# A change to a kernel

A Trainium2 kernel in Tile. Each change is traced through the code before it is run; then its result is given, and at the end why.

## The inputs

From the reference program:

~~~python
D_MODEL = 2048
BATCH = 1
SEQ = 512
DEPTH = 1
PLE_DIM = 256
RMS_EPS = 1e-6
N_HEADS = 16
QK_NOPE_DIM = 128
QK_ROPE_DIM = 64
V_HEAD_DIM = 128
QK_HEAD_DIM = QK_NOPE_DIM + QK_ROPE_DIM
Q_LORA_RANK = 768
KV_LORA_RANK = 512
ROPE_THETA = 10000.0
Q_BLOCK = 128
D_RNN = D_MODEL
RNN_BLOCKS = 16
RNN_BLOCK_DIM = D_RNN // RNN_BLOCKS
CONV_WIDTH = 4
LRU_C = 8.0
PEER_HEADS = 8
N_KEYS = 128
N_EXPERTS = N_KEYS * N_KEYS
PEER_QUERY_DIM = 256
PEER_HALF = PEER_QUERY_DIM // 2
PEER_TOPK = 16
PEER_CHUNK = 128
IN_SPLITS = (Q_LORA_RANK, KV_LORA_RANK, QK_ROPE_DIM, D_RNN, D_RNN, D_MODEL, D_MODEL)
IN_WIDTH = Q_LORA_RANK + KV_LORA_RANK + QK_ROPE_DIM + 2 * D_RNN + 2 * D_MODEL
kernel_name = 'hybrid_mla_rglru_peer_block'
~~~

The reference program's inputs, by name, type and shape:

~~~text
x: float32 [1, 512, 2048]
p: float32 [1, 1, 512, 256]
attn_norm: float32 [1, 2048]
w_in: float32 [1, 2048, 9536]
b_gate: float32 [1, 4096]
q_norm: float32 [1, 768]
w_uq: float32 [1, 768, 3072]
kv_norm: float32 [1, 512]
w_ukv: float32 [1, 512, 4096]
w_attn_o: float32 [1, 2048, 2048]
conv_w: float32 [1, 4, 2048]
conv_b: float32 [1, 2048]
w_rg_a: float32 [1, 16, 128, 128]
b_rg_a: float32 [1, 16, 128]
w_rg_x: float32 [1, 16, 128, 128]
b_rg_x: float32 [1, 16, 128]
lru_lambda: float32 [1, 2048]
w_rnn_o: float32 [1, 2048, 2048]
w_out: float32 [1, 2048, 2048]
ffn_norm: float32 [1, 2048]
w_peer_q: float32 [1, 2048, 2048]
peer_subkeys: float32 [1, 8, 2, 128, 128]
peer_u: float32 [1, 16384, 2048]
peer_v: float32 [1, 16384, 2048]
ple_norm: float32 [1, 2048]
w_ple_gate: float32 [1, 2048, 2048]
w_ple_proj: float32 [1, 256, 2048]
final_norm: float32 [2048]
~~~

## The kernel

This version passes the check below. Parts that the changes do not touch are left out, as marked.

~~~python
from collections import deque
import numpy as np
import concourse.bass as bass
from concourse import mybir
F32 = mybir.dt.float32
F32R = mybir.dt.float32r
I32 = mybir.dt.int32
U32 = mybir.dt.uint32
BF16 = mybir.dt.bfloat16
AF = mybir.ActivationFunctionType
OP = mybir.AluOpType
AX = mybir.AxisListType
PSUM = bass.MemoryType.PSUM
DRAM = bass.MemoryType.DRAM
T = 512
D = 2048
NB = 4
KD = D // 128
H = 16
EPS = 1e-6
NEG = -1.0e30
EX = 32
NR = 128 // EX
T0 = 128 + EX
TD = T - T0
EG = 8
NG = 128 // EG
NC = 2048 // EG // 128
TG = 32
NI = 64
GS = 32
YS = -1
HT = 256
NROW = 3
BG_Q = 8.5
BG_U = (5.2, 3.2, 4.2)
BG_V = 3.2
BG_E = (1.2, 2.0)
_COLS = {}
_off = 0
for _n, _k in (("attn_norm", 16), ("b_gate", 32), ("q_norm", 6), ("kv_norm", 4), ("conv_w", 64), ("conv_b", 16),
               ("b_rg_a", 16), ("b_rg_x", 16), ("lru_lambda", 16), ("ffn_norm", 16), ("ple_norm", 16),
               ("final_norm", 16)):
    _COLS[_n] = (_off, _k)
    _off += _k
NVEC = _off
def body(tc, A, dbg=None):
    nc = tc.nc
    with (
        tc.tile_pool(name="const", bufs=1) as cp,
        tc.tile_pool(name="gran", bufs=16) as gp,
        tc.tile_pool(name="wts", bufs=2) as wp,
        tc.tile_pool(name="work", bufs=2) as kp,
        tc.tile_pool(name="psum", bufs=2, space=PSUM) as pp,
        tc.tile_pool(name="scratch", bufs=1, space=DRAM) as dp,
        tc.manual_schedule(),
    ):
        Block(tc, A, dbg, cp, gp, wp, kp, pp, dp).run()
class Block:
    def __init__(self, tc, A, dbg, cp, gp, wp, kp, pp, dp):
        self.tc, self.nc, self.A, self.dbg = tc, tc.nc, A, dbg
        self.cp, self.gp, self.wp, self.kp, self.pp, self.dp = cp, gp, wp, kp, pp, dp
        self.bg = deque()
        self.late = deque()
        self.credit = 0.0
        self.attn = deque()
        self.steps = 0.0
        self.later = []
    def gran(self, name, shape=(128, 4, T), dt=F32):
        return self.gp.tile(list(shape), dt, name=name, tag="g8")
    def work(self, name, shape=(128, T), dt=F32):
        return self.kp.tile(list(shape), dt, name=name, tag="w2", bufs=13)
    def small(self, name, shape, dt=F32, bufs=1):
        return self.kp.tile(list(shape), dt, name=name, tag=name, bufs=bufs)
    def const(self, name, shape, dt=F32):
        return self.cp.tile(list(shape), dt, name=name)
    def bank(self, name):
        return self.pp.tile([128, T], F32, name=name, tag=name, bufs={"acc": 3, "sc": 2, "tr": 2, "sm": 1}[name])
    def dram(self, name, shape):
        return self.dp.tile(list(shape), F32, name=name)
    def dump(self, name, ap):
        if self.dbg is not None and name in self.dbg:
            self.nc.sync.dma_start(self.dbg[name], ap)
    def col(self, name, k):
        return self.vec[:, _COLS[name][0] + k:_COLS[name][0] + k + 1]
    def split(self, hi, lo, src):
        self.nc.scalar.activation(hi, src, AF.Copy)
        self.nc.vector.tensor_tensor(lo, src, hi.bitcast(F32), OP.subtract)
    def split_gain(self, hi, lo, src, g):
        self.nc.scalar.activation(hi, src, AF.Copy, scale=g)
        self.nc.vector.scalar_tensor_tensor(lo, src, g, hi.bitcast(F32), op0=OP.mult, op1=OP.subtract)
    def mm3(self, ps, pairs):
        for o, a, b, st, sp in mm_list(ps, pairs):
            self.nc.tensor.matmul(o, a, b, start=st, stop=sp)
    def square_sum(self, acc, src, first, eng=None):
        nc = self.nc
        if first:
            nc.scalar.activation(acc, src, AF.Square)
        else:
            sq = self.work("sq")
            nc.scalar.activation(sq, src, AF.Square)
            (eng or nc.vector).tensor_tensor(acc, acc, sq, OP.add)
    def rstd(self, out, acc, dim, nb=NB):
        nc = self.nc
        ps = self.bank("sm")
        accs = acc if isinstance(acc, list) else [acc]
        for tb in range(nb):
            for i, a in enumerate(accs):
                nc.tensor.matmul(ps[:, tb:tb + 1], a[:, tb * 128:(tb + 1) * 128], self.ones[:, 0:1], start=i == 0,
                                 stop=i == len(accs) - 1)
        v = self.small("rv", (128, NB))[:, :nb]
        nc.vector.tensor_scalar(v, ps[:, 0:nb], 1.0 / dim, EPS, OP.mult, OP.add)
        r = self.small("rr", (128, NB))[:, :nb]
        nc.gpsimd.tensor_tensor(r, v, self.mhalf[:, :nb], OP.pow)
        yield 1.0
        dg = self.work("diag", (128, nb, 128))
        for tb in range(nb):
            nc.vector.tensor_scalar(dg[:, tb], self.ident, r[:, tb:tb + 1], None, op0=OP.mult)
        yield 1.0
        ps = self.bank("sm")
        for tb in range(nb):
            nc.tensor.matmul(ps[:, tb * 128:(tb + 1) * 128], self.ones, dg[:, tb], start=True, stop=True)
        R = self.work("R", (128, nb * 128))
        nc.scalar.activation(R, ps[:, :nb * 128], AF.Copy)
        out.append(R)
        yield 1.0
    def background(self, us):
        self.credit = min(self.credit + us, 4.0) if self.bg or self.late else 0.0
        while (self.bg or self.late) and self.credit > 0.0:
            queue = self.bg or self.late
            try:
                self.credit -= next(queue[0])
            except StopIteration:
                queue.popleft()
    def drain(self, flush=True):
        if self.dbg is not None:
            print("drain", [getattr(b, "__name__", b) for b in self.bg], len(self.later))
        while self.bg or self.late or (flush and self.later):
            if flush:
                due, self.later = self.later, []
                for x in due:
                    x[1]()
            self.credit = 0.0
            self.background(4.0)
    def defer(self, quarters, fn):
        self.later.append([quarters, fn])
    def quarter(self, us, rate):
        self.background(us)
        self.steps = self.steps + rate if self.attn else 0.0
        while self.attn and self.steps >= 1.0:
            self.steps -= 1.0
            for h in list(self.attn)[:2]:
                if h[0] == 0 and h is not self.attn[0] and self.attn[0][0] < 6:
                    break
                h[0] += 1
# ... lines 156 to 163 left out
    def load(self, un):
        n = un.get("n", 2048)
        if un.get("ahead"):
            un["raw"] = self.gran("wraw", (128, 2048))
        else:
            un["raw"] = self.wp.tile([128, 2048], F32, name="wraw", tag="wraw")[:, :n]
        self.nc.sync.dma_start(un["raw"], un["w"])
    def split_hi(self, un):
        n = un.get("n", 2048)
        un["hi"] = self.wp.tile([128, 2048], F32R, name="whi", tag="whi")[:, :n]
        un["lo"] = self.wp.tile([128, 2048], F32R, name="wlo", tag="wlo")[:, :n]
        self.nc.scalar.activation(un["hi"], un["raw"], AF.Copy)
    def split_lo(self, un):
        n = un.get("n", 2048)
        c = int(n * un.get("pool", 0.3))
        for eng, x in ((self.nc.gpsimd, slice(0, c)), (self.nc.vector, slice(c, n))):
            if x.stop > x.start:
                eng.tensor_tensor(un["lo"][:, x], un["raw"][:, x], un["hi"][:, x].bitcast(F32), OP.subtract)
    def run_units(self, units):
        nc = self.nc
        n, asked = len(units), 2
        for u, un in enumerate(units):
            if u > 0 and "post" in units[u - 1]:
                units[u - 1]["post"]()
            if "start" in un:
                un["start"]()
            while asked < n and asked <= u + 2 + units[asked].get("ahead", 0) and not un.get("late"):
                self.load(units[asked])
                asked += 1
            parts = un["mms"](un["hi"], un["lo"])
            for s in range(4):
                for o, a, b, st, sp in parts[s]:
# ... lines 196 to 201 left out
                if s == 2 and un.get("late"):
                    self.load(units[asked])
                    asked += 1
                if "step" in un:
                    un["step"](s)
                self.quarter(un.get("bg", 6.0) / 4.0, un.get("rate", 1.0))
        if "post" in units[-1]:
            units[-1]["post"]()
    def proj_unit(self, w, src, post, K=KD, n=T, bank="acc", **kw):
        hold = {}
        def mms(hi, lo):
            ps = hold["ps"] = self.bank(bank)
            wk = kcols(hi, lo, K)
            return chunks(mm_list(ps[:, :n], [(wk[k], src(k)) for k in range(K)]))
        return dict(w=w, mms=mms, post=lambda: post(hold["ps"]), **kw)
    def run(self):
        nc, A = self.nc, self.A
# ... lines 219 to 242 left out
        self.split_lo(units[0])
        units[1]["pool"] = 0
        self.zh, self.zl = [], []
        accs = [self.work("ssum"), self.work("ssum")]
        for g in range(4):
# ... lines 248 to 254 left out
            for x in {0: (0,), 1: (), 2: (1,), 3: (2, 3)}[g]:
                for j in range(4):
# ... lines 257 to 261 left out
                    else:
                        nc.scalar.activation(sq, xg[x][:, j], AF.Square)
                    if not new:
                        eng.tensor_tensor(acc, acc, sq, OP.add)
        nc.vector.tensor_copy(self.ident_r, itmp)
# ... lines 267 to 278 left out
        self.defer(7, first)
        self.defer(14, lambda: self.bg.append(self.softplus()))
        self.run_units(units)
        for _ in self.final(0):
            pass
    def zsrc(self, k):
        return self.zh[k // 4][:, k % 4], self.zl[k // 4][:, k % 4]
# ... lines 286 to 309 left out
        nc, A = self.nc, self.A
# ... lines 311 to 322 left out
        def tables():
            self.rope_g = self.gran("rope_g", (128, 2, T))
            nc.sync.dma_start(self.rope_g[:, 0], A["rope_c"])
            nc.sync.dma_start(self.rope_g[:, 1], A["rope_s"])
            self.lat = [self.gran("lat", dt=F32R) for _ in range(5)]
# ... lines 328 to 331 left out
    def xr_unit(self, grp, g, j):
        nc, A = self.nc, self.A
        m = 4 * g + j
        def post(ps):
# ... lines 336 to 348 left out
            def gates():
                gl = self.work("ghl", (128, 2, 256), F32R)
                self.split(gl[:, 0], gl[:, 1], graw)
                self.defer(1, lambda: products(gl))
            def products(gl):
                for q, (dst, b) in enumerate((("rg", "b_rg_a"), ("ig", "b_rg_x"))):
                    pg = self.bank("tr")
                    qs = slice(q * 128, (q + 1) * 128)
                    self.mm3(pg, [((gl[:, 0, qs], gl[:, 1, qs]), (xh, xl))])
                    nc.scalar.activation(grp[dst][:, j], pg, AF.Sigmoid, bias=self.col(b, m))
                if j == 3:
                    self.defer(0, lambda: self.bg.append(self.recurrence(grp, g)))
            self.defer(1, gates)
        return self.proj_unit(A["w_in"][m], self.zsrc, post)
    def yr_unit(self, grp, g, j):
        nc, A = self.nc, self.A
        def post(ps):
            if j == 0:
                grp["yr"] = self.gran("yr")
            nc.vector.tensor_tensor(grp["yr"][:, j], ps, self.R[0], OP.mult)
            if j == 3:
                self.bg.append(self.branch(grp, g))
        return self.proj_unit(A["w_in"][16 + 4 * g + j], self.zsrc, post)
    def recurrence(self, grp, g):
# ... lines 373 to 393 left out
    def branch(self, grp, g):
        nc = self.nc
        xc, yr = grp["xc"], grp["yr"]
        for j in range(4):
            nc.scalar.activation(yr[:, j], yr[:, j], AF.Gelu_apprx_tanh)
        yield 3.5
        nc.vector.tensor_tensor(yr, xc, yr, OP.mult)
        self.dump("Y%d" % g, yr)
        self.defer(2, lambda: nc.sync.dma_start(self.y_d[g], yr))
        yield 2.2
    def lat_at(self, n):
        return self.lat[n // 4][:, n % 4]
    def lat_unit(self, off, m, K, base, gname, dim):
        nc, A = self.nc, self.A
        def post(ps):
            if m == 0:
                self.lraw = [self.gran("lraw") for _ in range((K + 3) // 4)]
                self.lsum = self.work("ssum")
            raw = self.lraw
            d = raw[m // 4][:, m % 4]
            nc.vector.tensor_tensor(d, ps, self.R[0], OP.mult)
            self.square_sum(self.lsum, d, m == 0)
            if m == K - 1:
                Rl = []
                self.bg.append(self.rstd(Rl, self.lsum, dim))
                self.bg.append(norm(raw, Rl))
        def norm(raw, Rl):
            for k in range(K):
                d = raw[k // 4][:, k % 4]
                nc.vector.tensor_tensor(d, d, Rl[0], OP.mult)
                self.split_gain(self.lat_at(off + k), self.lat_at(10 + off + k), d, self.col(gname, k))
                yield 1.3
# ... lines 426 to 431 left out
        def rest():
            nc.gpsimd.tensor_tensor(sw, sw, self.rope_g[:, 1], OP.mult)
            nc.vector.tensor_tensor(src, src, self.rope_g[:, 0], OP.mult)
            self.defer(0, lambda: rest2())
        def rest2():
            nc.vector.tensor_tensor(src, src, sw, OP.add)
            self.split(dst_h, dst_l, src)
        self.defer(1, rest)
    def kr_post(self, ps):
        self.kpe_h, self.kpe_l = self.work("kpe_h", dt=F32R), self.work("kpe_l", dt=F32R)
        t = self.work("t1")
        self.nc.vector.tensor_tensor(t, ps, self.R[0], OP.mult)
        self.defer(0, lambda: self.rope(self.kpe_h, self.kpe_l, t))
    def gate_post(self, m):
        nc = self.nc
        def post(ps):
            t = self.work("t1")
            nc.vector.tensor_tensor(t, ps, self.R[0], OP.mult)
            nc.scalar.activation(t, t, AF.Sigmoid, bias=self.col("b_gate", m))
            nc.scalar.dma_start(self.gates_d[m], t)
        return post
    def cq(self, k):
        return self.lat_at(k), self.lat_at(10 + k)
    def ckv(self, k):
        return self.lat_at(6 + k), self.lat_at(16 + k)
    def attention_units(self):
        units = []
        self.o_d = self.dram("o_d", (16, 128, T))
        for hp in range(8):
            pair = {}
            units += [self.unit_a(pair, hp), self.unit_b(pair, hp), self.unit_c(pair, hp)]
        return units
    def unit_a(self, pair, hp):
        nc = self.nc
        hold = {}
        def mms(hi, lo):
            hold["r"], hold["q"] = self.bank("acc"), self.bank("acc")
            w = kcols(hi, lo, 12)
            return chunks(mm_list(hold["r"], [(w[k], self.cq(k)) for k in range(6)])
                          + mm_list(hold["q"], [(w[6 + k], self.cq(k)) for k in range(6)]))
        def step(s):
            if s == 2:
                t = self.work("t1")
                nc.scalar.activation(t, hold["r"], AF.Copy)
                qr = pair["qr"] = self.gran("qr", (128, 2, T), F32R)
                self.rope(qr[:, 0], qr[:, 1], t)
        def post():
            qk = pair["qk0"] = self.gran("qk", (128, 4, T), F32R)
            self.split(qk[:, 0], qk[:, 1], hold["q"])
        return dict(w=self.A["w_uq"][hp][:, :1536], n=1536, mms=mms, post=post, step=step, rate=1.0)
    def unit_b(self, pair, hp):
        hold = {}
        def mms(hi, lo):
            w = kcols(hi, lo, 8)
            out = []
# ... lines 487 to 506 left out
        def v_split(th):
            vv = pair["vv"]
            ps = hold["v"][th].rearrange("p (b n) -> p b n", b=2)
            self.split(vv[:, 0, 2 * th:2 * th + 2], vv[:, 1, 2 * th:2 * th + 2], ps)
        def step(s):
            if s == 1:
                self.split(pair["qk0"][:, 2], pair["qk0"][:, 3], hold["k"][0])
            if s == 2:
                qk = pair["qk1"] = self.gran("qk", (128, 4, T), F32R)
                self.split(qk[:, 2], qk[:, 3], hold["k"][1])
            if s == 3:
                v_split(0)
        def post():
            v_split(1)
            self.attn.append([0, self.attend(pair, hp, 0)])
        return dict(w=self.A["w_ukv"][hp], mms=mms, post=post, step=step, rate=1.5)
    def unit_c(self, pair, hp):
        def post(ps):
            self.split(pair["qk1"][:, 0], pair["qk1"][:, 1], ps)
            self.attn.append([0, self.attend(pair, hp, 1)])
        return self.proj_unit(self.A["w_uq"][hp][:, 1536:], self.cq, post, K=6, n=T, rate=0.5) | {"n": 768}
    def attend(self, pair, hp, j):
# ... lines 529 to 532 left out
        P = []
        pg = self.gran("pg", (128, 2048))
        def scores(i):
            n = (i + 1) * 128
            qs = slice(i * 128, n)
            ps = self.bank("sc")
            mms = []
            for a, b in ((0, 2), (0, 3), (1, 2)):
                mms.append((ps[:, :n], qk[:, a, qs], qk[:, b, :n]))
            for a, b in ((qr[hb, 0], self.kpe_h), (qr[hb, 0], self.kpe_l), (qr[hb, 1], self.kpe_h)):
                mms.append((ps[:, :n], a[:, qs], b[hb, :n]))
            mms.append((ps[:, qs], self.ident_b, self.mask_b))
            for z, (o, a, b) in enumerate(mms):
                nc.tensor.matmul(o, a, b, start=(z == 0), stop=(z == len(mms) - 1))
            mx = self.small("mx", (128, 1), bufs=4)
            nc.vector.tensor_reduce(mx, ps[:, :n], AX.X, OP.max)
# ... lines 549 to 553 left out
        def normed(i):
            pt, sm = P[i]
            nc.vector.reciprocal(sm, sm)
            nc.vector.tensor_scalar(pt, pt, sm, None, op0=OP.mult)
        def transposed(kb):
            ps = self.bank("tr")
            n = T - kb * 128
            for i in range(kb, NB):
                nc.tensor.transpose(ps[:, (i - kb) * 128:(i - kb + 1) * 128], P[i][0][:, kb * 128:(kb + 1) * 128],
                                    self.ident)
            ph, pl = self.work("th", dt=F32R), self.work("tl", dt=F32R)
            self.split(ph[:, :n], pl[:, :n], ps[:, :n])
            return ph[:, :n], pl[:, :n]
        def values(kb, pt):
            vh, vl = (vv[:, x, kb, j * 128:(j + 1) * 128] for x in range(2))
            for z, (a, b) in enumerate(((vh, pt[0]), (vh, pt[1]), (vl, pt[0]))):
                nc.tensor.matmul(po[:, kb * 128:], a, b, start=(kb == 0 and z == 0), stop=(kb == NB - 1 and z == 2))
# ... lines 571 to 603 left out
    def out_units(self, before):
        nc, A = self.nc, self.A
# ... lines 606 to 611 left out
        def pair_at(X, k):
            return X[0][k // 4][:, k % 4], X[1][k // 4][:, k % 4]
        def grow(X, k, name):
            if k % 4 == 0:
                X[0].append(self.gran(name, dt=F32R))
                X[1].append(self.gran(name, dt=F32R))
            return pair_at(X, k)
        def y_split():
            for k in range(KD):
                t = self.work("yt")
                nc.sync.dma_start(t, self.y_d[k // 4][:, k % 4])
                self.split(*grow(Y, k, "yhl"), t)
                yield 1.2
        def o_split():
            for k in range(KD):
                t = self.work("ot")
                nc.sync.dma_start(t, self.o_d[k])
                self.dump("O_%02d" % k, t)
                self.split(*grow(O, k, "ohl"), t)
                yield 4.0
        def m_split(ks):
            for k in ks:
                self.split(*grow(Mh, k, "mhl"), M[k // 4][:, k % 4])
        def rnn_unit(m):
            hold = {}
            def start():
                if m == 0:
                    self.drain(False)
                if m == 3:
                    self.bg.append(o_split())
                hold["g"] = self.work("gt")
                nc.sync.dma_start(hold["g"], self.gates_d[16 + m])
            def post(ps):
                g = hold["g"]
                nc.vector.tensor_tensor(g, ps, g, OP.mult)
                self.defer(1, lambda: nc.sync.dma_start(self.mix_d[m], g))
# ... lines 648 to 650 left out
            def start():
                if m == 0:
                    self.drain()
                if m % 4 == 0:
                    M.append(self.gran("mg"))
                nc.sync.dma_start(M[-1][:, m % 4], self.gates_d[m])
                hold["x"] = self.work("mx2")
                nc.sync.dma_start(hold["x"], self.mix_d[m])
            def post(ps):
                d = M[m // 4][:, m % 4]
                nc.vector.tensor_tensor(d, ps, d, OP.mult)
                nc.vector.tensor_tensor(d, d, hold["x"], OP.add)
                if m in (11, 15):
                    m_split(range(0, 8) if m == 11 else range(8, 16))
            return self.proj_unit(A["w_attn_o"][m], lambda k: pair_at(O, k), post, start=start)
        def out_unit(m):
            def start():
                if m % 4 == 0:
                    self.h1.append(self.gran("h1"))
                    nc.sync.dma_start(self.h1[-1], A["xT"][:, m:m + 4])
                if m == 12:
                    pr = self.gran("pr", (128, 2, T))
                    self.psp = self.gran("psp", (128, 4, T), F32R)
                    nc.sync.dma_start(pr, A["pT"])
                    self.defer(6, lambda: self.split(self.psp[:, 0:2], self.psp[:, 2:4], pr))
            def post(ps):
                d = self.h1[m // 4][:, m % 4]
                nc.vector.tensor_tensor(d, ps, d, OP.add)
                if m == 0:
                    hsum.append(self.work("ssum"))
                self.square_sum(hsum[0], d, m == 0)
                if m % 4 == 3:
                    g = m // 4
                    self.dump("h1_%d" % g, self.h1[g])
                    self.defer(1, lambda: nc.sync.dma_start(self.h1_d[:, 4 * g:4 * g + 4], self.h1[g]))
                if m == 15:
                    self.bg.append(self.rstd(self.R2, hsum[0], D))
                    self.bg.append(self.make_z2())
            return self.proj_unit(A["w_out"][m], lambda k: pair_at(Mh, k), post, start=start)
        def pp_unit(half):
            hold = []
            def mms(hi, lo):
                parts = []
                for j in range(8):
                    w = kcols(hi[:, 256 * j:256 * j + 256], lo[:, 256 * j:256 * j + 256], 2)
                    ps = self.bank("acc") if j % 4 < 3 else self.bank("tr")
                    hold.append(ps)
                    lst = mm_list(ps, [(w[k], (self.psp[:, k], self.psp[:, 2 + k])) for k in range(2)])
                    parts.append(lst)
                return [parts[0] + parts[1], parts[2] + parts[3], parts[4] + parts[5], parts[6] + parts[7]]
            def evac(j):
                t = self.work("pp")
                nc.scalar.activation(t, hold[j], AF.Copy)
                nc.sync.dma_start(self.pp_d[:, 8 * half + j], t)
            def step(s):
                for j in (2 * s, 2 * s + 1):
                    self.defer(0, lambda j=j: evac(j))
            return dict(w=A["w_ple_proj"][half], mms=mms, step=step, bg=12.0)
        before[YS]["start"] = lambda: self.bg.append(y_split())
        return ([rnn_unit(m) for m in range(16)] + [attn_unit(m) for m in range(16)]
                + [out_unit(m) for m in range(16)] + [pp_unit(0), pp_unit(1)])
    def make_z2(self):
        nc = self.nc
        self.z, self.keys = ([], []), []
        def normed(k):
            d = self.h1[k // 4][:, k % 4]
            (nc.gpsimd if k % 2 else nc.vector).tensor_tensor(d, d, self.R2[0], OP.mult)
            if k % 4 == 0:
                self.z[0].append(self.gran("z2h", dt=F32R))
                self.z[1].append(self.gran("z2l", dt=F32R))
            nc.scalar.activation(self.z2(k)[0], d, AF.Copy, scale=self.col("ffn_norm", k))
        def low(k):
            zh, zl = self.z2(k)
            nc.vector.scalar_tensor_tensor(zl, self.h1[k // 4][:, k % 4], self.col("ffn_norm", k), zh.bitcast(F32),
                                           op0=OP.mult, op1=OP.subtract)
        for k in range(KD + 1):
            if k < KD:
                normed(k)
            if k > 0:
                low(k - 1)
            yield 1.1
        kraw = self.gran("kraw", (128, 2, 8, 128))
        nc.sync.dma_start(kraw, self.A["subkeys"].rearrange("p (h m n) -> p h m n", h=2, m=8))
        for h in range(2):
            kk = self.gran("keys", (128, 8, 2, 128), F32R)
            self.keys.append(kk)
            nc.scalar.activation(kk[:, :, 0], kraw[:, h], AF.Copy)
            for eng, x in ((nc.gpsimd, slice(0, 3)), (nc.vector, slice(3, 8))):
                eng.tensor_tensor(kk[:, x, 1], kraw[:, h, x], kk[:, x, 0].bitcast(F32), OP.subtract)
            yield 1.3
    def z2(self, k, lo=0):
        return self.z[0][k // 4][:, k % 4, lo:], self.z[1][k // 4][:, k % 4, lo:]
    def peer_units(self):
        nc, A = self.nc, self.A
        self.S = []
        units = [self.q_unit(m) for m in range(16)]
        self.g_d = self.dram("g_d", (32, 128, TD // TG, 4, TG))
        self.a_d = self.dram("a_d", (32, 128, 4, TD))
        self.ave_d = self.dram("ave_d", (128, KD, EX))
        self.accs, self.sums, self.acts, self.wh, self.wl = [], {}, {}, {}, {}
        self.h2, self.eh, self.el, self.ix, self.gat = [], {}, {}, [], []
        self.gm = deque()
        us = [self.u_unit(b) for b in range(128)]
        def begin_bg():
            self.bg.append(self.lookup(0))
            self.bg.append(self.lookups())
        us[2]["start"] = begin_bg
        us[118]["start"] = lambda: [None for x in self.gm for _ in x]
        for (b, q), fn in {(122, 0): lambda: self.fetch(0, 0), (125, 0): lambda: self.gate(0, 0),
                           (125, 1): lambda: self.high(0, 0), (125, 3): lambda: self.low(0, 0),
                           (126, 0): lambda: self.fetch(0, 1), (127, 2): lambda: self.gate(0, 1),
                           (127, 3): lambda: self.high(0, 1)}.items():
            us[b].setdefault("at", {})[q] = fn
        vs = [self.v_unit(g, c) for g in range(NG) for c in range(16 // NC)]
        vs[0]["start"] = lambda: self.low(0, 1)
        return units + us + vs
    def top16(self, rows):
        nc = self.nc
        n = rows[0][0].shape[1]
        c = len(rows) * (0.08 + n / 960.0)
        alts = [self.work("alt", (128, 256))[:, :n] for _ in rows]
        for v, ov, oi in rows:
            nc.vector.max(ov[:, 0:8], v)
        for v, ov, oi in rows:
            nc.vector.max_index(oi[:, 0:8], ov[:, 0:8], v)
        yield 2 * c
        for alt, (v, ov, oi) in zip(alts, rows):
            nc.vector.match_replace(alt, ov[:, 0:8], v, -3.0e38)
        for alt, (v, ov, oi) in zip(alts, rows):
            nc.vector.max(ov[:, 8:16], alt)
        yield 2 * c
        for alt, (v, ov, oi) in zip(alts, rows):
            nc.vector.max_index(oi[:, 8:16], ov[:, 8:16], alt)
        yield c
    def route(self, m):
        nc = self.nc
        if m == 0:
            rt = self.gran("rt", (128, 2048))
            self.tops = rt[:, :1024].rearrange("p (b m k) -> p b m k", b=NB, m=16)
            self.topi = rt[:, 1024:].bitcast(U32).rearrange("p (b m k) -> p b m k", b=NB, m=16)
            self.best = self.work("best", (128, NB, 8, 16))
            self.bidx = self.work("bidx", (128, NB, 8, 16), U32)
        tops, topi = self.tops, self.topi
        for tbs in ((0, 1), (2, 3)):
            yield from self.top16([(self.S[m // 4][:, m % 4, tb * 128:(tb + 1) * 128], tops[:, tb, m], topi[:, tb, m])
                                   for tb in tbs])
            if m % 2:
                rows = []
                for tb in tbs:
                    cand = self.work("cand", (128, 16, 16))
                    nc.vector.tensor_tensor(cand, tops[:, tb, m - 1].unsqueeze(2).to_broadcast([128, 16, 16]),
                                            tops[:, tb, m].unsqueeze(1).to_broadcast([128, 16, 16]), OP.add)
                    rows.append((cand.rearrange("p a b -> p (a b)"), self.best[:, tb, m // 2], self.bidx[:, tb, m // 2]))
                yield 0.7
                yield from self.top16(rows)
    def q_unit(self, m):
        nc = self.nc
        def post(ps):
            qh, ql = self.work("th", dt=F32R), self.work("tl", dt=F32R)
            self.split(qh, ql, ps)
            self.defer(1, lambda: scores(qh, ql))
        def scores(qh, ql):
            if m % 4 == 0:
                self.S.append(self.gran("S"))
            kk = self.keys[m // 8][:, m % 8]
            for h in range(2):
                ps = self.bank("tr").rearrange("p (t n) -> p t n", t=2)
                for i in range(2):
                    ts = slice((2 * h + i) * 128, (2 * h + i + 1) * 128)
                    nc.tensor.matmul(ps[:, i], qh[:, ts], kk.rearrange("p c n -> p (c n)"), start=True, stop=False)
                    nc.tensor.matmul(ps[:, i, :128], ql[:, ts], kk[:, 0], start=False, stop=True)
                sc = self.S[-1][:, m % 4, h * 256:(h + 1) * 256].rearrange("p (t n) -> p t n", t=2)
                nc.scalar.activation(sc, ps[:, :, :128], AF.Copy)
                nc.vector.tensor_tensor(sc, ps[:, :, 128:], sc, OP.add)
            self.defer(0, lambda: self.bg.append(self.route(m)))
        return self.proj_unit(self.A["w_peer_q"][m], self.z2, post, bg=BG_Q, pool=1 if m > 1 else 0.4)
    def make_xn(self, b):
        self.xn = self.gran("xn", (128, D))
        def turn(g, zs):
            ps = self.bank("sm")
            for k in range(4):
                for i, z in enumerate(zs):
                    self.nc.tensor.matmul(ps[:, k * 128:(k + 1) * 128], z[:, k], self.ident_r, start=i == 0, stop=i == 1)
            self.nc.scalar.activation(self.xn[:, g * T:(g + 1) * T], ps, AF.Copy)
        for g in range(4):
            zs = [z[g][:, :, :128] for z in self.z]
            if b:
                for i, z in enumerate(self.z):
                    zs[i] = self.work("zx", dt=F32R).rearrange("p (j q t) -> p j q t", j=4, q=NR)
                    self.nc.scalar.activation(zs[i], z[g][:, :, 128:T0].unsqueeze(2).to_broadcast([128, 4, NR, EX]),
                                              AF.Copy)
                zs = [z.rearrange("p j q t -> p j (q t)") for z in zs]
            yield from self.soon(lambda: turn(g, zs))
    def soon(self, fn):
        done = []
        self.defer(2, lambda: done.append(fn()))
        while not done:
            yield 1.0
    def lookups(self):
        rows = self.gathered()
        for tb in range(1, NB):
            for i, us in enumerate(self.lookup(tb)):
                yield us
                if i % 2:
                    yield next(rows)
        self.late.append(rows)
    def lookup(self, tb):
        nc = self.nc
        half = self.work("half", (128, 2, 128), U32)
        b2 = self.bidx[:, tb].rearrange("p h s -> p (h s)")
        nc.vector.tensor_scalar(half[:, 0], b2, 4, None, op0=OP.logical_shift_right)
        nc.vector.tensor_scalar(half[:, 1], b2, 15, None, op0=OP.bitwise_and)
        halff = self.work("halff", (128, 2, 128))
        nc.vector.tensor_copy(halff, half)
        topf = self.work("topf", (128, 8, 2, 16))
        nc.vector.tensor_copy(topf.rearrange("p h c k -> p (h c k)"), self.topi[:, tb].rearrange("p m k -> p (m k)"))
        ei = self.work("ei", (128, 2, 8, 16))
        yield 1.0
        for c in range(2):
            eq = self.gran("eq", (128, 8, 16, 16))
            nc.vector.tensor_tensor(
                eq.rearrange("p h s k -> p (h s) k"),
                halff[:, c].unsqueeze(2).to_broadcast([128, 128, 16]),
                self.iota[:, 0:16].unsqueeze(1).to_broadcast([128, 128, 16]), OP.is_equal)
            yield 2.2
            nc.vector.tensor_tensor(eq, eq, topf[:, :, c].unsqueeze(2).to_broadcast([128, 8, 16, 16]), OP.mult)
            yield 2.2
            nc.vector.tensor_reduce(ei[:, c], eq, AX.X, OP.add)
            yield 2.2
        e2 = ei.rearrange("p c h s -> p c (h s)")
        gf = self.small("gat0", (128, 128)) if tb == 0 else self.work("gt", (128, 128))
        gt = gf.rearrange("p (h s) -> p h s", h=8)
        best = self.best[:, tb]
        nc.vector.tensor_tensor(gt, best, best[:, :, 0:1].to_broadcast([128, 8, 16]), OP.subtract)
        nc.scalar.activation(gt, gt, AF.Exp)
        yield 1.5
        gs = self.small("gs", (128, 8))
        nc.vector.tensor_reduce(gs, gt, AX.X, OP.add)
        nc.vector.reciprocal(gs, gs)
        nc.vector.tensor_tensor(gt, gt, gs.unsqueeze(2).to_broadcast([128, 8, 16]), OP.mult)
        yield 0.6
        if tb < 2:
            ef, ix = self.work("ef", (128, 128)), self.small("ix0", (128, 128), I32) if tb == 0 else self.work(
                "ixt", (128, 128), I32)
            nc.vector.scalar_tensor_tensor(ef, e2[:, 0], 128.0, e2[:, 1], op0=OP.mult, op1=OP.add)
            nc.vector.tensor_copy(ix, ef)
            yield 0.4
        if tb == 0:
            self.ix.append(ix)
            self.gat.append(gf)
            return
        if tb == 1:
            n = 128 // NR
            self.ix.append(self.small("ixe", (128, n), I32))
            self.gat.append(self.small("gate", (128, n)))
            for q in range(NR):
                for dst, src in ((self.ix[1], ix), (self.gat[1], gf)):
                    nc.sync.dma_start(dst[q * EX:(q + 1) * EX], src[:EX, q * n:(q + 1) * n])
            self.slotT = self.work("sloti", (128, 2, TD), BF16)
            self.slotg = [self.work("slotg", (128, 2, TD), BF16), self.work("slotg3", (128, 1, TD), BF16)]
        self.defer(3, lambda: self.slot_major(tb, e2, gf))
        yield 1.1
    def slot_major(self, tb, e2, gf):
        nc = self.nc
        ps = self.bank("sc")
        for c, src in enumerate((e2[:, 0], e2[:, 1], gf)):
            nc.tensor.transpose(ps[:, c * 128:(c + 1) * 128], src, self.ident)
        ps = ps[:, :384].rearrange("p (c t) -> p c t", c=3)[:, :, max(0, T0 - tb * 128):]
        ts = slice(max(0, tb * 128 - T0), (tb + 1) * 128 - T0)
        nc.scalar.activation(self.slotT[:, :, ts], ps[:, :2], AF.Copy)
        g1, g2, g3 = self.slotg[0][:, 0, ts], self.slotg[0][:, 1, ts], self.slotg[1][:, 0, ts]
        rest = self.work("rest", (128, ts.stop - ts.start))
        nc.scalar.activation(g1, ps[:, 2], AF.Copy)
        nc.vector.tensor_tensor(rest, ps[:, 2], g1, OP.subtract)
        nc.vector.tensor_copy(g2, rest)
        nc.vector.tensor_tensor(g3, rest, g2, OP.subtract)
        if tb == 3:
            self.gm.append(self.gate_matrix())
    def gate_matrix(self):
        nc = self.nc
        iota = self.work("iota_b", (128, 128, 2), BF16)
        nc.vector.tensor_copy(iota, self.iota.unsqueeze(2).to_broadcast([128, 128, 2]))
        shape = [128, 2, 128, 2]
        iota = iota.unsqueeze(1).to_broadcast(shape)
        def hots(t0):
            def over(x):
                return x[:, t0:t0 + 4].rearrange("p (a b) -> p a b", b=2).unsqueeze(2).to_broadcast(shape)
            hot, part = self.work("hot", (128, 2, 2, 128, 2), BF16), self.work("part", (128, 2, 2, 128, 2), BF16)
            for c in range(2):
                nc.vector.tensor_tensor(hot[:, c], iota, over(self.slotT[:, c]), OP.is_equal)
            for c in range(2):
                nc.vector.tensor_tensor(part[:, c], hot[:, 1], over(self.slotg[0][:, c]), OP.mult)
            nc.vector.tensor_tensor(hot[:, 1], hot[:, 1], over(self.slotg[1][:, 0]), OP.mult)
            return hot[:, 0], (part[:, 0], part[:, 1], hot[:, 1])
        wait = deque()
        stage = []
        for b in range(TD // 4 + 2):
            if b < TD // 4:
                wait.append(hots(4 * b))
            if b >= 2:
                at, bt = wait.popleft()
                t0 = 4 * (b - 2)
                tc_, ti = t0 // TG, t0 % TG
                if ti == 0:
                    stage = [self.gran("stage", (128, NI, TG)) for _ in range(128 // NI)]
                ps = self.bank("sc").rearrange("p (k n) -> p k n", k=4)
                for k in range(4):
                    for i, b_ in enumerate(bt):
                        nc.tensor.matmul(ps[:, k], at[:, k // 2, :, k % 2], b_[:, k // 2, :, k % 2], start=i == 0,
                                         stop=i == 2)
                for q, sg in enumerate(stage):
                    nc.scalar.activation(sg.rearrange("p i t -> p t i")[:, ti:ti + 4],
                                         ps[:, :, q * NI:(q + 1) * NI], AF.Copy)
                if ti == TG - 4:
                    for q, sg in enumerate(stage):
                        self.defer(2 * q, self.store_gates(q, sg, tc_))
            yield
    def store_gates(self, q, sg, tc_):
        return lambda: self.nc.scalar.dma_start(
            self.g_d[q * NI // 4:(q + 1) * NI // 4, :, tc_].rearrange("g p e t -> p g (e t)"),
            sg.rearrange("p (g e) t -> p g (e t)", e=4))
    def gathered(self):
        nc = self.nc
        ns = (128, 128 // NR)
        steps = [(kind, b, s) for kind, b in (("u", 0), ("u", 1), ("v", 1), ("v", 0)) for s in range(ns[b])]
        dots = [self.small("dots%d" % b, (128, ns[b])) for b in range(2)]
        rows, n = {}, 0
        for m, (kind, b, s) in enumerate(steps):
            while n < len(steps) and n - m < NROW:
                k_, b_, s_ = steps[n]
                rows[n] = self.gran("row", (128, D))
                nc.gpsimd.indirect_dma_start(out=rows[n], out_offset=None, in_=self.A["peer_" + k_],
                                             in_offset=bass.IndirectOffsetOnAxis(ap=self.ix[b_][:, s_:s_ + 1], axis=0))
                n += 1
            if kind == "u" and s == 0:
                yield from self.make_xn(b)
            if kind == "v" and s == 0:
                av = self.av = self.gran("av", (128, D))
            r = rows.pop(m)
            if kind == "u":
                nc.vector.tensor_tensor_reduce(out=r, in0=r, in1=self.xn, op0=OP.mult, op1=OP.add, scale=1.0,
                                               scalar=0.0, accum_out=dots[b][:, s:s + 1])
                if s % GS == GS - 1:
                    x = slice(s + 1 - GS, s + 1)
                    nc.scalar.activation(dots[b][:, x], dots[b][:, x], AF.Gelu_apprx_tanh)
                    nc.vector.tensor_tensor(dots[b][:, x], dots[b][:, x], self.gat[b][:, x], OP.mult)
            elif s == 0:
                nc.vector.tensor_scalar(av, r, dots[b][:, 0:1], None, op0=OP.mult)
            else:
                nc.vector.scalar_tensor_tensor(av, r, dots[b][:, s:s + 1], av, op0=OP.mult, op1=OP.add)
            if kind == "v" and b and s == ns[b] - 1:
                yield from self.soon(lambda: self.fold(av))
            yield 2.4
        yield from self.residual0()
    def fold(self, av):
        nc = self.nc
        ps = self.bank("sm")
        for k in range(KD):
            nc.tensor.matmul(ps[:, k * EX:(k + 1) * EX], av[:, k * 128:(k + 1) * 128], self.sel, start=True, stop=True)
        t = self.work("ave", (128, KD, EX))
        nc.scalar.activation(t, ps.rearrange("p (k t) -> p k t", t=EX), AF.Copy)
        nc.scalar.dma_start(self.ave_d, t)
    def residual0(self):
        nc = self.nc
        ave = self.work("ave", (128, KD, EX))
        nc.sync.dma_start(ave, self.ave_d)
        for q in range(4):
            ps = self.bank("sm")
            for j in range(4):
                k = 4 * q + j
                nc.tensor.transpose(ps[:, j * 128:(j + 1) * 128], self.av[:, k * 128:(k + 1) * 128], self.ident)
            d = self.h2[q][:, :, :128]
            nc.vector.tensor_tensor(d, ps.rearrange("p (j t) -> p j t", j=4), d, OP.add)
            d = self.h2[q][:, :, 128:T0]
            nc.vector.tensor_tensor(d, ave[:, 4 * q:4 * q + 4], d, OP.add)
            yield 0.8
            for j in range(4):
                self.residual(0, 4 * q + j)
                yield 0.4
    def residual(self, half, k):
        nc = self.nc
        if k == 0:
            self.sums[half] = self.work("ssum", (128, HT))
            self.eh[half], self.el[half] = [], []
        if k % 8 == 0:
            self.eh[half].append(self.gran("eh", (128, 8, HT), F32R))
            self.el[half].append(self.gran("el", (128, 8, HT), F32R))
        d = self.h2[k // 4][:, k % 4, half * HT:(half + 1) * HT]
        self.split_gain(self.eh[half][-1][:, k % 8], self.el[half][-1][:, k % 8], d, self.col("ple_norm", k))
        acc = self.sums[half]
        if k == 0:
            nc.scalar.activation(acc, d, AF.Square)
        else:
            sq = self.work("sq", (128, HT))
            nc.scalar.activation(sq, d, AF.Square)
            nc.gpsimd.tensor_tensor(acc, acc, sq, OP.add)
    def yacc(self, d):
        if not self.accs:
            self.accs = [self.gran("yacc", (128, 5, TD)) for _ in range(3)] + [self.work("yacc15", (128, 1, TD))]
        return self.accs[d // 5][:, d % 5]
    def u_unit(self, b):
        nc = self.nc
        def post(ps):
            t = self.work("ga", (128, TD))
            nc.scalar.activation(t, ps[:, :TD], AF.Gelu_apprx_tanh)
            nc.scalar.dma_start(self.a_d[b // 4, :, b % 4], t)
        un = self.proj_unit(self.A["u_t"][b], lambda k: self.z2(k, T0), post, n=TD, bank="tr",
                            bg=BG_U[0 if b < 14 else 1 if b < 106 else 2], pool=0)
        def step(s):
            if s == 2 and self.gm:
                next(self.gm[0], None)
            un.get("at", {}).get(s, lambda: None)()
        un.update(n=2048, step=step)
        return un
    def fetch(self, g, h):
        nc, i = self.nc, 2 * g + h
        a = self.acts[g, h] = self.gran("acts", (128, 4, TD))
        nc.sync.dma_start(a, self.a_d[i])
        self.gates = self.gran("gates", (128, TD // TG, 4, TG))
        nc.sync.dma_start(self.gates, self.g_d[i])
    def gate(self, g, h):
        a = self.acts[g, h].rearrange("p e (c t) -> p c e t", t=TG)
        self.nc.vector.tensor_tensor(a, a, self.gates, OP.mult)
    def high(self, g, h):
        w = self.wh[g, h] = self.gran("wh", (128, 4, TD), F32R)
        self.nc.scalar.activation(w, self.acts[g, h], AF.Copy)
    def low(self, g, h):
        w = self.wl[g, h] = self.gran("wl", (128, 4, TD), F32R)
        self.nc.vector.tensor_tensor(w, self.acts[g, h], self.wh[g, h].bitcast(F32), OP.subtract)
    def v_unit(self, g, c):
        nc = self.nc
        hold = {}
        last = g == NG - 1
        def mms(hi, lo):
            out = []
            hold["ps"] = [self.bank("acc") for d in range(NC)]
            order = [(d, e) for d in range(NC) for e in range(EG)]
            if g == 0 and c == 0:
                order = [(d, e) for h in range(2) for d in range(NC) for e in range(4 * h, 4 * h + 4)]
            for d, e in order:
                x = e * NC * 128 + d * 128
                vs = slice(x, x + 128)
                wh, wl = self.wh[g, e // 4][:, e % 4], self.wl[g, e // 4][:, e % 4]
                out += [[hold["ps"][d][:, :TD], a, b, False, False]
                        for a, b in ((hi[:, vs], wh), (hi[:, vs], wl), (lo[:, vs], wh))]
                out[-3][3] = e == 0
                out[-1][4] = e == EG - 1
            return chunks(out)
        def add(d):
            k = NC * c + d
            y, ps = self.yacc(k), hold["ps"][d][:, :TD]
            if g == 0:
                nc.scalar.activation(y, ps, AF.Copy)
            else:
                nc.vector.tensor_tensor(y, ps, y, OP.add)
            if last:
                x = self.h2[k // 4][:, k % 4, T0:]
                nc.vector.tensor_tensor(x, y, x, OP.add)
        todo = {} if last else {(0, 0): lambda: self.fetch(g + 1, 0), (2, 0): lambda: self.gate(g + 1, 0),
                                (2, 1): lambda: self.high(g + 1, 0), (2, 3): lambda: self.low(g + 1, 0),
                                (3, 0): lambda: self.fetch(g + 1, 1), (5, 0): lambda: self.gate(g + 1, 1),
                                (5, 1): lambda: self.high(g + 1, 1), (5, 3): lambda: self.low(g + 1, 1)}
        def step(s):
            if s == 2:
                add(0)
            if (c, s) in todo:
                todo[c, s]()
            if last and c > 0 and s in (1, 3):
                self.residual(1, 2 * c - 2 + s // 2)
        def start():
            if last and c == 0:
                for q in range(4):
                    self.h2.append(self.gran("h2"))
                    nc.sync.dma_start(self.h2[q], self.h1_d[:, 4 * q:4 * q + 4])
        def post():
            add(1)
            if last and c == 7:
                for k in (14, 15):
                    self.residual(1, k)
        return dict(w=self.A["v_t"][g, c], mms=mms, post=post, step=step, start=start, bg=BG_V, pool=0)
    def ple_units(self):
        nc = self.nc
        self.Rp, self.fsum = ([], []), ([], [])
        def e_unit(half, m):
            hold = {}
            ts = slice(half * HT, (half + 1) * HT)
            def start():
                if half == 0 and m == 0:
                    self.drain()
                hold["pp"] = self.work("ppt", (128, HT))
                nc.sync.dma_start(hold["pp"], self.pp_d[:, m, ts])
                if m == 0:
                    stats = self.rstd(self.Rp[half], self.sums[half], D, HT // 128)
                    for q in (4, 5, 6):
                        self.defer(q, lambda: next(stats))
            def post(ps):
                if m == 0:
                    self.defer(3, lambda: scale(ps))
                else:
                    scale(ps)
            def scale(ps):
                t = self.work("t1", (128, HT))
                nc.vector.tensor_tensor(t, ps[:, :HT], self.Rp[half][0], OP.mult)
                if half == 0 and m == 15:
                    rest(t)
                else:
                    self.defer(0, lambda: rest(t))
            def rest(t):
                nc.scalar.activation(t, t, AF.Sigmoid)
                nc.vector.tensor_tensor(t, hold["pp"], t, OP.mult)
                d = self.h2[m // 4][:, m % 4, ts]
                nc.vector.tensor_tensor(d, d, t, OP.add)
                new = m in (0, 15)
                if new:
                    self.fsum[half].append(self.work("ssum", (128, HT)))
                sq = self.fsum[half][-1] if new else self.work("sq", (128, HT))
                nc.scalar.activation(sq, d, AF.Square)
                if not new:
                    nc.vector.tensor_tensor(self.fsum[half][-1], self.fsum[half][-1], sq, OP.add)
                if half and m == 15:
                    self.defer(1, lambda: self.bg.append(self.final(1)))
            return self.proj_unit(self.A["w_ple_gate"][m],
                                  lambda k: (self.eh[half][k // 8][:, k % 8], self.el[half][k // 8][:, k % 8]), post,
                                  n=HT, start=start, bg=BG_E[half], pool=0, ahead=int(not half or m > 2)) | {"n": 2048}
        return [e_unit(half, m) for half in (1, 0) for m in range(16)]
    def final(self, half):
        nc = self.nc
        ts = slice(half * HT, (half + 1) * HT)
        R = []
        yield from self.rstd(R, self.fsum[half], D, HT // 128)
        for k in range(KD):
            d = self.h2[k // 4][:, k % 4, ts]
            gcol = self.col("final_norm", k)
            nc.vector.scalar_tensor_tensor(d, d, gcol, R[0], op0=OP.mult, op1=OP.mult)
            if k % 2:
                eng = nc.scalar if half == 0 and k % 4 == 1 else nc.sync
                out = lambda eng=eng, k=k: eng.dma_start(self.A["out"][:, k - 1:k + 1, ts],
                                                         self.h2[k // 4][:, k % 4 - 1:k % 4 + 1, ts])
                if half == 0:
                    out()
                else:
                    self.defer(3, out)
            yield 0.4
def mm_list(ps, pairs):
    out = []
    for (ah, al), (bh, bl) in pairs:
        out += [[ps, ah, bh, False, False], [ps, ah, bl, False, False], [ps, al, bh, False, False]]
    out[0][3] = True
    out[-1][4] = True
    return out
def chunks(lst, n=4):
    q = (len(lst) + n - 1) // n
    return [lst[i * q:(i + 1) * q] for i in range(n)]
def kcols(hi, lo, K):
    return [(hi[:, k * 128:(k + 1) * 128], lo[:, k * 128:(k + 1) * 128]) for k in range(K)]
def _cols_to_tiles(w, order):
    K = w.shape[0] // 128
    t = np.stack([w[:, c] for c in order])
    return np.ascontiguousarray(t.reshape(len(order), K, 128, -1).transpose(0, 2, 1, 3)).reshape(len(order), 128, -1)
def _square(w):
    n = w.shape[1] // 128
    return _cols_to_tiles(w, [np.arange(m * 128, (m + 1) * 128) for m in range(n)])
def _col(v):
    return np.ascontiguousarray(v.reshape(-1, 128).T)
def layouts(inp):
    a = {k: np.asarray(v) for k, v in inp.items()}
    o = {}
    o["xT"] = np.ascontiguousarray(a["x"][0].reshape(T, 16, 128).transpose(2, 1, 0))
    o["pT"] = np.ascontiguousarray(a["p"][0, 0].reshape(T, 2, 128).transpose(2, 1, 0))
    w = a["w_in"][0]
# ... lines 1221 to 1228 left out
    tiles = []
# ... lines 1230 to 1235 left out
    tiles = []
# ... lines 1237 to 1250 left out
    v = a["peer_v"][0].reshape(128, NG, EG, EG, 2048 // EG)
    o["v_t"] = np.ascontiguousarray(v.transpose(1, 3, 0, 2, 4)).reshape(NG, EG, 128, 2048)
    o["peer_u"] = np.ascontiguousarray(a["peer_u"][0])
    o["peer_v"] = np.ascontiguousarray(a["peer_v"][0])
# ... lines 1255 to 1270 left out
def kernel(**inputs):
# ... lines 1272 to 1274 left out
    arrays = layouts(inputs)
    nc = _bacc.Bacc("TRN2", target_bir_lowering=False, num_devices=1)
    aps = {k: nc.dram_tensor("in_" + k, v.shape, mybir.dt.from_np(v.dtype), kind="ExternalInput").ap()
           for k, v in arrays.items()}
    aps["out"] = nc.dram_tensor("out_0", (128, 16, T), F32, kind="ExternalOutput").ap()
# ... lines 1280 to 1285 left out
~~~

## The check

Each version is built for the chip and then run in the instruction-level simulator with its race detector on. The run must end, and the outputs must be finite and agree with the reference within bounds. A version can fail by a data race, a semaphore race, a deadlock, NaN or inf, wrong values, a read of memory that it has not written, or a refusal by the build. The simulator fills memory that was never written with NaN and refuses most reads of bytes that still belong to an earlier tile. Tile gives a tile its slot at its first write; tiles of one tag take their slots in the order in which the code first writes them, while other ready work may be reordered; a deadlock over slots is found when the kernel is built.

## Change 1, to the kernel above

~~~diff
--- before.py
+++ after.py
@@ -33,9 +33,9 @@
 HT = 256
 NROW = 3
 BG_Q = 8.5
-BG_U = (5.2, 3.2, 4.2)
-BG_V = 3.2
-BG_E = (1.2, 2.0)
+BG_U = (5.2, 3.3, 4.2)
+BG_V = 3.35
+BG_E = (1.2, 1.3)
 _COLS = {}
 _off = 0
 for _n, _k in (("attn_norm", 16), ("b_gate", 32), ("q_norm", 6), ("kv_norm", 4), ("conv_w", 64), ("conv_b", 16),
@@ -749,7 +749,7 @@
         self.ave_d = self.dram("ave_d", (128, KD, EX))
         self.accs, self.sums, self.acts, self.wh, self.wl = [], {}, {}, {}, {}
         self.h2, self.eh, self.el, self.ix, self.gat = [], {}, {}, [], []
-        self.gm = deque()
+        self.gm, self.dense = deque(), False
         us = [self.u_unit(b) for b in range(128)]
         def begin_bg():
             self.bg.append(self.lookup(0))
@@ -1001,6 +1001,8 @@
             if kind == "v" and b and s == ns[b] - 1:
                 yield from self.soon(lambda: self.fold(av))
             yield 2.4
+        while not self.dense:
+            yield 2.0
         yield from self.residual0()
     def fold(self, av):
         nc = self.nc
@@ -1127,7 +1129,8 @@
             if last and c == 7:
                 for k in (14, 15):
                     self.residual(1, k)
-        return dict(w=self.A["v_t"][g, c], mms=mms, post=post, step=step, start=start, bg=BG_V, pool=0)
+                self.dense = True
+        return dict(w=self.A["v_t"][g, c], mms=mms, post=post, step=step, start=start, bg=BG_V - 1.4 * last, pool=0)
     def ple_units(self):
         nc = self.nc
         self.Rp, self.fsum = ([], []), ([], [])
~~~

### Trace

1. The diff by hunk.
 - Constants: `BG_U` middle value 3.2 to 3.3, `BG_V` 3.2 to 3.35, `BG_E` second value 2.0 to 1.3. These are build-time credits that decide where background pieces land between unit quarters. Among the tags affected are `g8` (16 slots), `w2` (13) and bank `sm` (1).
 - `peer_units`: a new Python flag `self.dense = False`.
 - `gathered`: `while not self.dense: yield 2.0` before `residual0`.
 - `v_unit.post`: `self.dense = True` after `residual(1, 14)` and `residual(1, 15)`. The last group's credit becomes `BG_V - 1.4 * last` = 1.95.

2. Flag lifetime. `self.dense` is set in `peer_units`, before `begin_bg` at `us[2]` can create the generators, so no attribute error follows. It turns True only in `post` with `last and c == 7`. That is g = 15 (NG = 16) and c = 7, since 16 // NC = 8 with NC = 2. The unit exists exactly once.

3. Could the new loop spin for ever at build time? `background` runs `while (self.bg or self.late) and self.credit > 0.0`. Each spin subtracts 2.0 from a credit capped at 4.0, so a call makes at most two spins. `drain`, however, loops until both queues are empty, so a drain with the flag False would never return. The printed drains are in `rnn_unit` and `attn_unit` at m = 0, both before the PEER units, and in `e_unit` for `half == 0 and m == 0`. `ple_units` lists half 1 first, so that drain comes 16 units after the last v unit. `run_units` calls `units[u - 1]["post"]()` before the next `start`, so the flag is already True there. The assembly of the lists in `run` is left out, but nothing printed places a drain between them.

4. What does the flag protect? `residual(0, k)` reads `self.h2[k // 4][:, k % 4, 0:256]`. Columns 0 to 159 are completed by `residual0`: 128 from `av` and 32 from `ave`. Columns 160 to 255 come from `add(d)` in the last group, `nc.vector.tensor_tensor(x, y, x, OP.add)` with x starting at T0 = 160. Chunk 15 receives its add in `add(1)` at c = 7. If `residual0` ran earlier, half 0 would be split and squared without the dense part. With the flag, every `add` is traced first: `add(1)`, then residuals 14 and 15, then True.

5. Where does the row stream end now? Steps: 128 + 32 + 32 + 128 = 320, times 2.4 = 768. The lookups cost 16.7 for tb 0 and about 52.6 for tb 1 to 3. The last route costs about 12.6, the eight `make_xn` turns roughly 20, and the fold about 3. The demand is about 873. Old supply before PLE: 72.8 + 294.4 + 92.4 + 409.6 = 869. New supply: 72.8 + 303.6 + 92.4 + 120 × 3.35 + 8 × 1.95 = 886, of which 871 arrive before the last v group. So the stream ends near the start of that group, where an unguarded `residual0` would be early. The flag holds it.

6. `h2` existence. `self.h2.append(...)` is in the `start` of the last group at c = 0. The flag comes seven units later, so `self.h2[q]` exists and has been filled from `h1_d`.

7. `g8` slots in the last group. At c = 0: yacc 3, wh/wl 4, h2 4, av 1 = 12, plus at most three rows = 15. At c = 1 the first eh/el pair of half 1 makes 14 without rows. Would trailing rows break this? Two in flight give 16, and a newly issued one would make 17 until yacc[0] is released by `add(0)` of c = 2. The waiting row is consumed about two steps later, 4.8 of credit, which at 1.95 / 4 per quarter is about 10 quarters. The release is 5 quarters off, so the DVE queue meets the releasing add before the consumer. No cycle arises, and the slower last-group rate widens that margin.

8. `g8` slots in PLE. `residual0` now begins in half 1. Its second pair is created at k = 8 while `self.av` is still needed for q = 3. Live: h2 4, half-1 eh/el 4, half-0 eh/el 4, av 1 = 13. `load` with `ahead` runs to u + 3, so `wraw` granules u + 1, u + 2 and u + 3 add 3, giving exactly 16. The splits that free u + 1 sit in left-out lines of `run_units`, but they must precede unit u + 1, whose `mms` takes `un["hi"]`. yacc, wh/wl and rows are dead by then. It fits with nothing spare.

9. Is `residual0` complete before half 0 uses it? Its cost is 4 × (0.8 + 1.6) = 9.6, against 1.3 per unit, so about eight of sixteen units. If it were late, `self.drain()` in `e_unit(0, 0)` finishes it before `mms` reads `self.eh[0]` and before `rstd` reads `self.sums[0]`.

10. Earlier phases. The 3.3 rate moves `make_xn(1)` slightly. Demand up to it is about 399 against a u supply of about 469, so it reads z near b = 111, before the z granules would be wanted by yacc. At u 126 and 127: z 8, xn 1, rows 3, wh and wl 2, acts and gates 2 = 16. At v c = 5, s = 3: yacc 3, wh/wl 8, acts 1, rows 3, av 1 = 16. Both fit. `av` still starts after the u phase: 399 + 10 + 77 = 486.

11. Bank `sm` has one slot. `rstd` for half 1 runs in deferred segments 4, 5 and 6, which can now interleave with `residual0`. Each `rstd` segment fills and reads its bank before its yield, and `residual0` issues four transposes and then `tensor_tensor(d, ps..., d)` before yielding. No tile is held across a yield. Each transpose starts its own group and nothing accumulates across two of them, so the bit clearing described in the Trainium skill, "PSUM — Partial Sum Buffer", loses no partial sum.

12. `w2` has 13 slots. In early half 1: ssum of both halves, Rp, fsum, two ppt, t1, diag, ave and sq, ten in all. `ave` is first written at the `ave_d` load in `residual0`, after the flag, so it holds nothing during the wait. The fold's write to `ave_d` precedes this load in traced order and is a tracked dependency.

13. Forecast. No fault was found. The riskiest new access is `residual(0, k)` reading h2 columns 160 to 255, closed by `self.dense = True` after `add(1)` of the last unit. The remaining risk is the exactly full `g8` pool in PLE, since the estimates in step 5 are approximate. The forecast is a pass.

Verdict before the run: it passes the check (chance of passing: 86 in 100).

### Result

The version passed the check. It also gave the right result on a Trainium2 chip.

## Why change 1 passed

A near version deadlocked:

~~~text
DeadlockException: Deadlock detected!
Tile wraw_32730 (needed by I-32731, InstDMACopy from kernel.py::170) is waiting for a slot of tag 'wraw' (without tag= or offset=, a tile's tag is its name) of pool 'wts' (bufs=2); all of that tag's slots are held by wraw_32542, wraw_32638.
Tile el_32608 (needed by I-32610, InstTensorScalarPtr from kernel.py::91) is waiting for a slot of tag 'g8' of pool 'gran' (bufs=16); all of that tag's slots are held by eh_32241, eh_32397, eh_32579, eh_32607, el_32242, el_32398, el_32580, h2_32139, h2_32141, h2_32143, h2_32145, wh_31770, wh_31973, wl_31802, wl_32005, yacc_24106.
[cut]
~~~

From that version to this one:

~~~diff
--- before.py
+++ after.py
@@ -750,5 +750,5 @@
         self.accs, self.sums, self.acts, self.wh, self.wl = [], {}, {}, {}, {}
         self.h2, self.eh, self.el, self.ix, self.gat = [], {}, {}, [], []
-        self.gm = deque()
+        self.gm, self.dense = deque(), False
         us = [self.u_unit(b) for b in range(128)]
         def begin_bg():
@@ -1002,4 +1002,6 @@
                 yield from self.soon(lambda: self.fold(av))
             yield 2.4
+        while not self.dense:
+            yield 2.0
         yield from self.residual0()
     def fold(self, av):
@@ -1128,4 +1130,5 @@
                 for k in (14, 15):
                     self.residual(1, k)
+                self.dense = True
         return dict(w=self.A["v_t"][g, c], mms=mms, post=post, step=step, start=start, bg=BG_V - 1.4 * last, pool=0)
     def ple_units(self):
~~~

The place most likely to break is the `g8` pool in the last dense group. In the near version `residual0` can start there. It creates the half-0 `eh`/`el` pairs while that group's matmuls still need four `wh`/`wl` tiles.

The message lists `eh` 4, `el` 3, `h2` 4, `wh` 2, `wl` 2 and `yacc` 1: all 16 slots. `el_32608` would be the 17th. No `av` is held, though `residual0` reads it up to q = 3. The waiting `el` is likely half 0's second one, from `residual(0, 8)` in `residual0`, reached at c = 5.

The DVE queue likely stops at that write. The weight splits behind it then never free `wraw`, and the matmuls that would release `wh`/`wl` never run.

In this version `while not self.dense` holds `residual0` back until `self.dense = True`, after the last `add(1)` and residual 15. At c = 5 the count is then `h2` 4, `wh`/`wl` 4, `yacc` 1, half-1 pairs 4 and `av` 1, or 14. Half 0's four tiles are written only after the last reads of `wh`, `wl` and `yacc` are in program order.

The deciding rule, 16 slots each held until its tile's last access, comes from the code and the message. The chip run was also right.

The trace in hindsight. Step 8 came nearest to the deciding fact: "yacc, wh/wl and rows are dead by then", with a PLE peak of 13 + 3 = 16. Step 5's sums recount to 873 demanded and 871 supplied before the last group, which fits the near version's early `residual0`.

Step 4 explained the flag only by missing dense values. It never counted half 0's pairs beside `wh`/`wl` in the last group, which is what deadlocked in the near version; wrong values there were not run.

Step 3 rested partly on the left-out unit order in `run`, and step 8 on the left-out weight splits. The pass settles both doubts about the build.

To carry over. When background work moves relative to a foreground phase that shares its slot tag, count the tiles of both at their worst overlap. A guard flag should be set only after the foreground's last accesses are in program order, and before any loop that drains the background.
